# A change to a kernel

A Trainium2 kernel in raw Bass. Each change is traced through the code before it is run; then its result is given, and at the end why.

## The inputs

From the reference program:

~~~python
D_MODEL = 1024
BATCH = 1
SEQ = 512
DEPTH = 1
D_RNN = 1280
RNN_BLOCKS = 10
RNN_BW = D_RNN // RNN_BLOCKS
CONV_W = 4
LRU_C = 8.0
N_HEADS = 8
HEAD_DIM = 128
D_ATT = N_HEADS * HEAD_DIM
KV_RANK = 256
IDX_HEADS = 8
IDX_DIM = 64
TOPK_MAX = 256
Q_BLOCK = 128
IDX_SCALE = IDX_DIM ** -0.5 * IDX_HEADS ** -0.5
ATT_SCALE = HEAD_DIM ** -0.5
N_GROUPS = 4
EXP_PER_GROUP = 8
N_EXPERTS = N_GROUPS * EXP_PER_GROUP
TOP_K_INNER = 2
D_EXPERT = 512
MOE_BLOCK = 128
N_BRANCH = 2
EPS = 1e-6
SPLITS = (D_RNN, D_RNN, D_ATT, KV_RANK, IDX_HEADS * IDX_DIM, IDX_DIM, IDX_HEADS, N_BRANCH * D_MODEL)
D_IN = sum(SPLITS)
DEPTH_2 = 2
GRID_W = 64
NA_HEADS = 8
NA_HEAD_DIM = 64
NA_WIDTH = NA_HEADS * NA_HEAD_DIM
NA_WIN_ROWS = 8
NA_WIN_COLS = 16
NA_COL_BLOCK = NA_WIN_COLS
NA_KEY_COL_BLOCK = 2 * NA_WIN_COLS
DIFF_HEADS = 4
DIFF_HEAD_DIM = 64
DIFF_QK_WIDTH = DIFF_HEADS * 2 * DIFF_HEAD_DIM
DIFF_V_WIDTH = DIFF_HEADS * 2 * DIFF_HEAD_DIM
MLA_HEADS = 8
MLA_NOPE_DIM = 64
MLA_V_DIM = 64
def setup_inputs(seed=0):
    out = dict(first_inputs(seed))
    for name, value in second_inputs(seed + 1).items():
        if name != "x":
            out[name + "_2"] = value
    return out
def setup_inputs(seed=0):
    import zlib
    import numpy as np
    out = dict(_drawn_inputs(seed))
    spreads = {}
    factors = {'b_mod': 3.206,
     'norm1_g': 5.235,
     'conv_b': 6.79,
     'b_rg_a': 8.0,
     'b_rg_x': 8.0,
     'kv_norm_g': 8.0,
     'norm2_g': 7.306,
     'b_group': 7.373,
     'b_expert': 8.0,
     'final_g': 5.48,
     'b_gate_2': 8.0,
     'na_rpb_2': 8.0,
     'diff_lambda_2': 6.224,
     'diff_subln_g_2': 8.0,
     'mla_q_norm_g_2': 8.0,
     'mla_kv_norm_g_2': 8.0,
     'w_mla_qb_2': 5.013,
     'w_mla_kvb_2': 2.988}
    for name, (base, spread) in spreads.items():
        noise = np.random.default_rng([zlib.crc32(name.encode()), seed]).standard_normal(out[name].shape)
        drawn = base * np.exp(spread * noise) if base else spread * noise
        out[name] = __import__('jax').numpy.asarray(drawn.astype(out[name].dtype))
    for name, factor in factors.items():
        out[name] = (out[name] * factor).astype(out[name].dtype)
    return out
~~~

## The kernel

This version passes the check below. Parts that the changes do not touch are left out, as marked.

~~~python
from contextlib import ExitStack
import math
import numpy as np
import concourse.bass as bass
from concourse import mybir
P = 128
SEQ = 512
D = 1024
DC = D // P
NQB = SEQ // P
D_RNN = 1280
RC = D_RNN // P
CONV_W = 4
LRU_C = 8.0
HEADS = 8
KV_RANK = 256
KVC = KV_RANK // P
# ... lines 18 to 33 left out
D_FF = 2816
FFC = D_FF // P
# ... lines 36 to 40 left out
MQ_RANK = 384
MQC = MQ_RANK // P
MLA_QK = 96
NA_SCALE = 64 ** -0.5
DIFF_SCALE = 64 ** -0.5
MLA_SCALE = MLA_QK ** -0.5
NA_KEYS = [(0, 2), (0, 3), (1, 4), (2, 4)]
EARLY = 3
MIXED = ((("o", 0), ("g", 0)), (("o", 1), ("g", 1)), (("o", 2), ("o", 3)), (("o", 4), ("g", 2)), (("o", 5), ("o", 6)), (("o", 7),))
CHUNKS = 16
# ... lines 51 to 53 left out
MOD_SLOTS = 4 * D // P // 2
MG_SLOTS = 2 * D * D // (CHUNKS * P * P)
# ... lines 56 to 66 left out
def stream_plan():
    gates = [(f"{name}{m}", n * CHUNKS) for m in range(MG_SLOTS) for name, n in (("mg", 1), ("mod", MOD_SLOTS // MG_SLOTS))]
# ... lines 69 to 110 left out
class Bank:
    def __init__(self, ps, banks, full, free):
        self.ps, self.banks, self.full, self.free = ps, banks, full, free
        self.made, self.took = 0, 0
    def claim(self, pe):
        if self.made >= 2:
            pe.wait_ge(self.free, self.made - 1)
        b = self.banks[self.made % 2]
        self.made += 1
        return self.ps[:, b, :]
    def take(self, eng):
        b = self.banks[self.took % 2]
        self.took += 1
        eng.wait_ge(self.full, self.took)
        return self.ps[:, b, :]
def build(nc, xT, crow, wmod, wfirst, wlayers, consts, vectors, brow, lamv, rpb, w13, w2, out):
# ... lines 127 to 138 left out
    with ExitStack() as ctx:
# ... lines 140 to 157 left out
        ident, ones = K("ident"), K("ones")
# ... lines 159 to 171 left out
        negmax, rsum, rinv = sm(8), sm(8), sm(8)
# ... lines 173 to 195 left out
        PT = at("PT", 169, [P, NQB, SEQ])
        Bb = at("Bb", 177, [P, SEQ])
        Pb = at("Pb", 183, [P, 3, SEQ])
# ... lines 199 to 218 left out
        v2 = at("v2", 112, [P, NQB, SEQ])
        near = at("near", 120, [P, 2, 10 * P])
        rp = at("rp", 130, [P, 2, 3 * P])
        P2 = at("P2", 137, [P, 4, SEQ])
        PT2 = at("PT2", 145, [P, NQB, SEQ])
        PT2s = [PT2, at("PT2b", 181, [P, NQB, SEQ])]
        o2 = at("o2", 153, [P, 4, SEQ])
# ... lines 226 to 233 left out
        ml_gate = [sg[:, 0, :], sg[:, 1, :], sg3[:], P2[:, 3, :], sqb[:, 0, :], sqb[:, 1, :], acc[:], K("dist")[:, 0:SEQ]]
        cq = at("cq", 137, [P, MQC, SEQ])
        ckv2 = at("ckv2", 143, [P, KVC, SEQ])
# ... lines 237 to 240 left out
        vM = at("vM", 128, [P, NQB, SEQ])
# ... lines 242 to 248 left out
        g_hi = at("g_hi", 96, [P, FFC, SEQ], F32R)
        g_lo = at("g_lo", 140, [P, FFC, SEQ], F32R)
        g_f = at("g_f", 140, [P, FFC, SEQ])
# ... lines 252 to 261 left out
        A = Bank(ps, (0, 1), sem("a_full"), sem("a_free"))
        B = Bank(ps, (2, 3), sem("b_full"), sem("b_free"))
        dve_step, pool_step = sem("dve_step"), sem("pool_step")
# ... lines 265 to 275 left out
        sc_rdy, mx_rdy, exp_done, p_norm, turned, pt_rdy, att_rdy = (
            sem(n) for n in ("sc_rdy", "mx_rdy", "exp_done", "p_norm", "turned", "pt_rdy", "att_rdy"))
# ... lines 278 to 287 left out
        mixed_rows, h2_rdy, b1_rdy, summed, centered, x_rdy = (sem(n) for n in (
            "mixed_rows", "h2_rdy", "b1_rdy", "summed", "centered", "x_rdy"))
# ... lines 290 to 296 left out
        cnt = {"hi": 0, "t_a": 0, "t_d": 0, "sq_a": 0, "sq_d": 0, "sq_p": 0, "nv_a": 0, "nv_d": 0, "nv_p": 0, "dv": 0, "av": 0, "pv": 0}
        plan = {"at": -1, "owed": 0, "mod": 0}
        def after(eng, ins, s, key):
            ins.then_inc(s, 1)
            cnt[key] += 1
            eng.wait_ge(s, cnt[key])
        def chunk(pe, c, n=1):
            slot = c // CHUNKS
            if slot != plan["at"]:
                assert not plan["owed"]
# ... lines 307 to 313 left out
                if q is None:
# ... lines 315 to 318 left out
        def views(c, n=1):
            slot, o = c // CHUNKS, (c % CHUNKS) * P
            q = split_no(slot)
            if q is None:
# ... lines 323 to 328 left out
        def tile(pe, bank, c0, rhs, nk, m=P, wait=None):
            for k in range(nk):
                w = chunk(pe, c0 + k)
                if wait is not None:
                    wait(k)
                ins = pe.matmul(bank, w[:, 0:m], rhs[:, k, :], start=(k == 0), stop=(k == nk - 1))
                if k < nk - 1:
                    said(ins)
            return ins
        def tile3(pe, bank, c0, hi, lo, nk, m=P, wait=None):
            for k in range(nk):
                wh, wl = chunk(pe, c0 + k)
                if wait is not None:
                    wait(k)
                said(pe.matmul(bank, wh[:, 0:m], hi[:, k, :], start=(k == 0), stop=False))
                pe.matmul(bank, wh[:, 0:m], lo[:, k, :], start=False, stop=False)
                ins = pe.matmul(bank, wl[:, 0:m], hi[:, k, :], start=False, stop=(k == nk - 1))
            return ins
        def squares_pe(pe, n):
# ... lines 348 to 350 left out
            for s in range(NQB):
                ins = pe.matmul(b[:, s:s + 1], acc[:, s * P:(s + 1) * P], ones[:, 0:1], start=True, stop=True)
# ... lines 353 to 363 left out
        def squares(act, X, n, wait=None):
            for c in range(n):
                if wait is not None:
# ... lines 367 to 372 left out
        def weights_hi(act, c, ahead=2):
# ... lines 374 to 376 left out
            while cnt["hi"] < min(upto, len(split)) and split[cnt["hi"]] < min(slot + SLOTS - 1, end):
                q, g = cnt["hi"], split[cnt["hi"]]
# ... lines 379 to 381 left out
                act.activation(w_hi[:, q % HI_SLOTS, :], wring[:, g % SLOTS, :], ACT.Copy).then_inc(hi_rdy, 1)
                cnt["hi"] += 1
        def weights_lo(pool, slot):
            q = split_no(slot)
            if q is not None:
# ... lines 387 to 389 left out
        def norm_hi(act, b):
            for c in range(DC):
                cnt["t_a"] += 1
                act.wait_ge(t_rdy, cnt["t_a"])
                act.activation(x_hi[:, c, :], x_lo_f[b[1]][:, c, :], ACT.Identity, bias=b[0][:, c:c + 1]).then_inc(y_hi_rdy, 1)
# ... lines 395 to 409 left out
        def inverse_root(dve, width, eps):
            b = B.take(dve)
            dve.tensor_scalar(n_var, b[:, 0:NQB], 1.0 / width, eps, ALU.mult, ALU.add).then_inc(B.free, 1)
            dve.wait_ge(B.free, B.took)
            dve.reciprocal(n_rec, n_var).then_inc(norm_var, 1)
            cnt["nv_d"] += 1
            dve.wait_ge(norm_rstd, cnt["nv_d"])
            after(dve, dve.tensor_tensor(n_var, n_var, n_inv, ALU.mult), dve_step, "dstep")
            after(dve, dve.tensor_tensor(n_var, n_var, n_inv, ALU.mult), dve_step, "dstep")
            after(dve, dve.tensor_scalar(n_var, n_var, -0.5, 1.5, ALU.mult, ALU.add), dve_step, "dstep")
            dve.tensor_tensor(n_inv, n_inv, n_var, ALU.mult).then_inc(inv_rdy, 1)
        def spread(dve):
            dve.tensor_copy(rstd, B.take(dve)).then_inc(B.free, 1)
            dve.wait_ge(B.free, B.took)
# ... lines 424 to 429 left out
        def add_up(dve, X, c):
            dve.tensor_tensor(acc[:], X[:, 0, :] if c == 1 else acc[:], X[:, c, :], ALU.add).then_inc(summed, 1)
            cnt["sum"] = cnt.get("sum", 0) + 1
            dve.wait_ge(summed, cnt["sum"])
        def center(dve, X):
            b = B.take(dve)
            dve.tensor_scalar(acc[:], b, 1.0 / D, None, ALU.mult).then_inc(B.free, 1)
            dve.wait_ge(B.free, B.took)
# ... lines 438 to 441 left out
        def mean_pe(pe):
            cnt["sum_p"] = cnt.get("sum_p", 0) + DC - 1
            pe.wait_ge(summed, cnt["sum_p"])
            pe.matmul(B.claim(pe), ones, acc[:], start=True, stop=True).then_inc(B.full, 1)
        def normed(dve, X, Y, g, b, turn=False):
            sum_squares(dve, DC)
            inverse_var(dve, D, LN_EPS)
            for c in range(DC):
                after(dve, dve.scalar_tensor_tensor(out=X[:, c, :], in0=X[:, c, :], scalar=g[:, c:c + 1], in1=rstd,
                                                    op0=ALU.mult, op1=ALU.mult), dve_step, "dstep")
# ... lines 452 to 460 left out
        def scale_split(dve, X, to, g, b, rdy, turn=False):
# ... lines 462 to 466 left out
            for c in range(DC):
                y = x_lo_f[to][:, c, :]
                ins = dve.scalar_tensor_tensor(out=X[:, c, :] if turn else y, in0=X[:, c, :], scalar=g[:, c:c + 1], in1=rstd, op0=ALU.mult, op1=ALU.mult)
                if turn:
                    after(dve, ins, dve_step, "dstep")
# ... lines 472 to 486 left out
        A_ATT = A_ROWS = RC + 2 * RC + KVC + 4 + 1 + 1 + RC + 2 * DC + HEADS + HEADS + 2 * NQB + HEADS
        def woven(pe, c0, x, tiles, start, units):
            state = {}
            def fill(i):
                t, u = divmod(i - start, units)
# ... lines 492 to 495 left out
                n = DC // units
# ... lines 497 to 501 left out
                if u == units - 1:
                    ins.then_inc(A.full, 1)
            return fill
        def units_pe(pe, units, ready, Pb=Pb, fill=None):
            U = len(units)
            for i in range(U + 3):
                if i < U:
                    u = units[i]
                    k = cnt["pv"] + i
                    ready(i)
                    if k >= 2:
                        pe.wait_ge(exp_done, k - 1)
                    ins = pe.matmul(ps[:, 4 + k % 2, 0:u["nk"] * P], u["q"], u["k"], start=True, stop=True)
                    ins.then_inc(sc_rdy, 1)
                if fill is not None:
                    fill(i)
# ... lines 518 to 524 stand in the diff
                        ins = pe.transpose(ps[:, 6 + k % 2, j * P:(j + 1) * P], Pb[:, k % 3, j * P:(j + 1) * P], ident)
                    ins.then_inc(turned, 1)
                if i >= 3 and "sum" in units[i - 3]:
                    pe.wait_ge(pt_rdy, cnt["pv"] + i - 2)
                    units[i - 3]["sum"](pe)
            cnt["pv"] += U
        def units_dve(dve, units, Pb=Pb):
            U = len(units)
            def norm(i):
                k = cnt["dv2"] + i
                n = units[i]["nk"] * P
# ... lines 536 to 541 stand in the diff
                dve.wait_ge(sc_rdy, k + 1)
                s = ps[:, 4 + k % 2, 0:n]
                m = negmax[:, k % 4:k % 4 + 1]
                if "bias" in u:
                    b = u["bias"](dve)
                    if k >= 2:
                        dve.wait_ge(exp_done, k - 1)
                    after(dve, dve.scalar_tensor_tensor(out=Lb[:, k % 2, 0:n], in0=s, scalar=u["scale"], in1=b,
                                                        op0=ALU.mult, op1=ALU.add), dve_step, "dstep")
                    dve.reduce_max(m, Lb[:, k % 2, 0:n], AX_X, negate=True).then_inc(mx_rdy, 1)
# ... lines 552 to 568 stand in the diff
                    k = cnt["av2"] + i
                    n = u["nk"] * P
                    act.wait_ge(mx_rdy, k + 1)
# ... lines 572 to 579 stand in the diff
                    u = units[i - 2]
                    k = cnt["av2"] + i - 2
                    act.wait_ge(turned, k + 1)
                    t = ps[:, 6 + k % 2, 0:u["nk"] * P].rearrange("p (j q) -> p j q", q=P)
                    act.activation(PTs[u["h"] % len(PTs)][:, 0:u["nk"], u["qb"] * P:(u["qb"] + 1) * P], t, ACT.Copy).then_inc(pt_rdy, 1)
                if len(PTs) == 2:
                    finished(i)
                if between is not None:
                    between(i)
            cnt["av2"] += U
        cnt.update({"dv2": 0, "av2": 0, "dstep": 0, "astep": 0, "pfix": 0})
        def na_units():
            units, i0 = [], 0
# ... lines 593 to 610 stand in the diff
            cnt["near"] = cnt.get("near", 0) + 1
            dve.wait_ge(near_rdy, cnt["near"])
        def mla_units():
            units = []
# ... lines 615 to 627 stand in the diff
        pair_banks = ((4, 5), (2, 3))
        dsa = []
        for h in range(HEADS):
            for qb in range(NQB):
                dsa.append({"nk": qb + 1, "qb": qb, "h": h, "scale": DSA_SCALE,
                            "q": qT[:, h, qb * P:(qb + 1) * P], "k": kT[:, h, 0:(qb + 1) * P]})
                def bias(dve, h=h, qb=qb):
# ... lines 635 to 637 left out
                    after(dve, dve.scalar_tensor_tensor(
                        out=Bb[:, 0:n], in0=d, scalar=-(2.0 ** (-8.0 * (h + 1) / HEADS)),
                        in1=sel[:, o:o + qb + 1, :].rearrange("p j q -> p (j q)"), op0=ALU.mult, op1=ALU.add),
                        dve_step, "dstep")
                    return Bb[:, 0:n]
                dsa[-1]["bias"] = bias
            def total(pe, h=h):
                b = A.claim(pe)
                for j in range(NQB):
                    ins = pe.matmul(b[:, j * P:SEQ], vS[:, j, h * P:(h + 1) * P], PT[:, j, j * P:SEQ],
# ... lines 648 to 652 left out
        def layer_pe(pe, l):
# ... lines 654 to 658 left out
            def values(c0, wait=None):
                for j in range(NQB):
                    b = A.claim(pe)
                    for k in range(DC):
# ... lines 663 to 669 left out
                        if j == 0 and wait is not None:
                            wait(k)
                        xh, xl = (x[:, k, j * P:(j + 1) * P] for x in xa)
                        said(pe.matmul(b, xh, wh, start=(k == 0), stop=False))
                        pe.matmul(b, xh, wl, start=False, stop=False)
                        ins = pe.matmul(b, xl, wh, start=False, stop=(k == DC - 1))
                    ins.then_inc(A.full, 1)
# ... lines 677 to 682 stand in the diff
            values(base["df_v"])
            def turn(perm, m, n=P):
                pe.wait_ge(A.free, m)
                pe.matmul(B.claim(pe)[0:n, :], perm[0:n, 0:n], raw[0:n, (cnt["rp"]) % 2, :], start=True, stop=True).then_inc(B.full, 1)
                cnt["rp"] += 1
            for m in range(8):
                tile3(pe, A.claim(pe), base["df_qk"] + m * DC, *xa, DC).then_inc(A.full, 1)
                if m >= 1:
                    turn(K("perm_d"), A.made - 1)
            turn(K("perm_d"), A.made)
            pe.wait_ge(B.free, B.made)
            pe.wait_ge(roped, l * 16 + 8)
            U = len(pairs)
            fill = woven(pe, base["df_g"], xa, DC, 1, 2)
            for i in range(U + 3):
                if i < U:
                    h, qb = pairs[i]
                    k = l * U + i
# ... lines 701 to 707 left out
                if 2 <= i < U + 2:
                    k = l * U + i - 2
# ... lines 710 to 712 left out
                    for j in range(NQB):
                        ins = pe.transpose(ps[:, 6 + k % 2, j * P:(j + 1) * P], P2[:, 2 * (k % 2), j * P:(j + 1) * P], ident)
                    ins.then_inc(pair_turned, 1)
                if i >= 3 and pairs[i - 3][1] == NQB - 1:
                    h = pairs[i - 3][0]
                    pe.wait_ge(pair_pt, l * U + i - 2)
                    b = A.claim(pe)
                    for j in range(NQB):
                        ins = pe.matmul(b, v2[:, j, h * P:(h + 1) * P], PT2s[h % 2][:, j, :], start=(j == 0), stop=(j == NQB - 1))
                    ins.then_inc(A.full, 1)
            for m in range(MQC + KVC):
# ... lines 724 to 729 left out
            kr_copied = A.made
            for n, step in enumerate(MIXED):
# ... lines 732 to 736 left out
                if n in (1, 3):
                    squares_pe(pe, (MQC, KVC)[n // 2])
# ... lines 739 to 742 left out
            pe.wait_ge(lat_rdy, (l + 1) * (MQC + KVC))
            for h in range(HEADS):
                tile(pe, A.claim(pe)[0:MLA_QK, :], base["qb"] + h * MQC, cq, MQC, MLA_QK).then_inc(A.full, 1)
                if h >= 1:
                    turn(K("perm_m"), A.made - 1, MLA_QK)
            turn(K("perm_m"), A.made, MLA_QK)
            for h in range(0, HEADS, 2):
                tile(pe, A.claim(pe), base["kvb_k"] + (h // 2) * KVC, ckv2, KVC).then_inc(A.full, 1)
            for s_ in range(NQB):
                b = A.claim(pe)
                for k in range(KVC):
                    ins = pe.matmul(b, ckv2[:, k, s_ * P:(s_ + 1) * P], chunk(pe, base["kvb_v"] + 4 * k, 4), start=(k == 0), stop=(k == KVC - 1))
                    if k < KVC - 1:
                        said(ins)
# ... lines 757 to 762 stand in the diff
                out_tile(base["ml_o"] + 4 * m, 2, m)
            pe.wait_ge(merged_rdy, (l + 1) * 3 * DC)
            for m in range(DC):
# ... lines 766 to 768 left out
            for m in range(FFC):
# ... lines 770 to 772 left out
            for m in range(DC):
                tile3(pe, B.claim(pe), base["ffn_out"] + m * FFC, g_hi, g_lo, FFC,
                     wait=(lambda k: pe.wait_ge(hid_rdy, l * FFC + k + 1)) if m == 0 else None).then_inc(B.full, 1)
            mean_pe(pe)
            norm_pe(pe, DC)
        def layer_act(act, l):
            def copy(to, n=P):
                act.activation(to, A.take(act)[0:n, :], ACT.Copy).then_inc(A.free, 1)
            base = {name: end1 + l * size2 + c for name, c in two.items()}
            def gate(to, branch, m):
                act.activation(to, A.take(act), ACT.Tanh, scale=0.5, bias=half_b[l][:, branch * DC + m:branch * DC + m + 1]).then_inc(A.free, 1)
            def na_gates(i):
                if i >= 6 and i % 4 == 2:
                    gate(uT[:, (i - 6) // 4, :], 0, (i - 6) // 4)
            def na_weights(i):
# ... lines 788 to 792 left out
            def ml_gates(i):
                if 10 <= i <= 26 and i % 4 == 2:
                    gate(ml_gate[i // 4 + 1], 2, i // 4 + 1)
            def ml_weights(i):
                if i in (9, 17, 25):
                    weights_hi(act, base["ml_g"] + (i // 8 - 1) * CHUNKS)
            for j in range(NA_TILES):
                weights_hi(act, end1 + l * size2 + two["na_v"] + (CHUNKS if j == NA_TILES - 1 else 0))
                copy(v2[:, j, :])
# ... lines 802 to 811 stand in the diff
                weights_hi(act, end1 + l * size2 + two["df_v"] + (CHUNKS if s_ == NQB - 1 else 0))
                copy(v2[:, s_, :])
            for m in range(8):
# ... lines 815 to 818 left out
            U = len(pairs)
            for i in range(U + 3):
                if i < U:
                    k = l * U + i
                    if k >= 2:
                        act.wait_ge(pair_turned, k - 1)
                    for a in range(2):
                        act.wait_ge(pair_mx, 2 * k + a + 1)
                        act.activation(P2[:, 2 * (k % 2) + a, :], ps[:, pair_banks[k % 2][a], :], ACT.Exp,
                                       bias=negmax[:, 2 * (k % 2) + a:2 * (k % 2) + a + 1], scale=DIFF_SCALE,
                                       accum_out=rsum[:, 2 * (k % 2) + a:2 * (k % 2) + a + 1]).then_inc(pair_exp, 1)
                if 2 <= i < U + 2:
                    k = l * U + i - 2
                    act.wait_ge(pair_turned, k + 1)
                    h, qb = pairs[i - 2]
                    act.activation(PT2s[h % 2][:, :, qb * P:(qb + 1) * P], ps[:, 6 + k % 2, :].rearrange("p (j q) -> p j q", q=P),
                                   ACT.Copy).then_inc(pair_pt, 1)
                df_gates(i)
                if i >= 3 and pairs[i - 3][1] == NQB - 1:
                    copy(o2[:, pairs[i - 3][0], :])
                if i % 4 == 2:
                    weights_hi(act, base["df_g"] + (i // 4) * CHUNKS)
            act.wait_ge(A.free, A.took)
            squares(act, o2[:, 0:1, :], 1)
            for h in range(4):
                if h + 1 < 4:
                    squares(act, o2[:, h + 1:h + 2, :], 1)
                weights_hi(act, end1 + l * size2 + two["cq"] + h * DC)
                copy(cq[:, h, :] if h < MQC else ckv2[:, h - MQC, :])
                root(act)
            for m in range(4 - MQC, KVC):
# ... lines 850 to 852 left out
            latents_copied = A.took
# ... lines 854 to 857 left out
            squares(act, cq, MQC)
# ... lines 859 to 861 left out
            squares(act, ckv2, KVC)
# ... lines 863 to 871 left out
            act.wait_ge(merged_rdy, (3 * l + 2) * DC)
            for h in range(0, HEADS, 2):
                b = A.take(act)
                act.activation(k96[0:64, h, :], b[0:64, :], ACT.Copy)
# ... lines 876 to 885 stand in the diff
                weights_hi(act, end1 + l * size2 + two["out2"] + m * DC)
            squares(act, hT, DC, lambda c: act.wait_ge(centered, DC + 2 * DC * l + c + 1))
            root(act)
            norm_hi(act, (V(f"ln1_b{l}"), 1))
            for m in range(FFC):
                weights_hi(act, end1 + l * size2 + two["ffn_in"] + 2 * m * DC)
                act.activation(g_f[:, m, :], A.take(act), ACT.Silu).then_inc(A.free, 1)
            for c in range(0, DC * FFC, CHUNKS):
# ... lines 894 to 898 left out
        def layer_dve(dve, l):
            step = lambda ins: after(dve, ins, dve_step, "dstep")
            TT, TS, STT = dve.tensor_tensor, dve.tensor_scalar, dve.scalar_tensor_tensor
            def merge(n, m):
                k = (3 * l + n) * DC + m
                g = (uT[:, m, :], df_gate[:, m, :], ml_gate[m])[n]
                STT(out=g, in0=g, scalar=1.0, in1=B.take(dve), op0=ALU.add, op1=ALU.mult).then_inc(B.free, 1)
                dve.wait_ge(B.free, B.took)
# ... lines 907 to 915 left out
            def heads_split():
                for c in range(4):
                    step(dve.tensor_copy(o_hi[:, c, :], o2[:, c, :]))
                    TT(o_lo[:, c, :], o2[:, c, :], o_hi[:, c, :].bitcast(F32), ALU.subtract).then_inc(o2_rdy, 1)
            def rope(x, to, cos, sin, n=P):
                step(TT(to, x, cos, ALU.mult))
                TT(x, B.take(dve)[0:n, :] if n != 32 else B.take(dve)[64:MLA_QK, :], sin, ALU.mult).then_inc(B.free, 1)
                dve.wait_ge(B.free, B.took)
# ... lines 924 to 932 stand in the diff
            for m in range(8):
                dve.wait_ge(A.free, a + m + 1)
                rope(raw[:, m % 2, :], qk2[:, m, :], K("cos_d"), K("sin_d")).then_inc(roped, 1)
            a += 8
            U = len(pairs)
            def pair(i):
                k = l * U + i
                c = 2 * (k % 2)
                dve.wait_ge(pair_exp, 2 * (k + 1))
                step(dve.reciprocal(rinv[:, c:c + 2], rsum[:, c:c + 2]))
                step(TT(rinv[:, c + 1:c + 2], rinv[:, c + 1:c + 2], lam_neg[:, l:l + 1], ALU.mult))
                step(TS(P2[:, c + 1, :], P2[:, c + 1, :], rinv[:, c + 1:c + 2], None, ALU.mult))
                STT(out=P2[:, c, :], in0=P2[:, c, :], scalar=rinv[:, c:c + 1], in1=P2[:, c + 1, :], op0=ALU.mult, op1=ALU.add).then_inc(pair_norm, 1)
            for i in range(U):
                k = l * U + i
                for q in range(2):
                    c = 2 * (k % 2) + q
                    dve.wait_ge(pair_sc, 2 * k + q + 1)
                    step(dve.reduce_max(negmax[:, c:c + 1], ps[:, pair_banks[k % 2][q], :], AX_X, negate=True))
                    TS(negmax[:, c:c + 1], negmax[:, c:c + 1], DIFF_SCALE, None, ALU.mult).then_inc(pair_mx, 1)
                if i >= 1:
                    pair(i - 1)
            pair(U - 1)
            a += 4 + DC
            for h in range(4):
# ... lines 958 to 961 left out
                STT(out=o2[:, h, :], in0=o2[:, h, :], scalar=subg[:, l:l + 1], in1=rstd, op0=ALU.mult, op1=ALU.mult).then_inc(o_rdy, 1)
            dve.wait_ge(A.free, a)
            a += MQC + KVC + 1 + EARLY
            dve.wait_ge(o_rdy, 4 * (l + 1))
            heads_split()
            for n, parts in enumerate(MIXED):
# ... lines 968 to 970 left out
                if n in (1, 3):
                    sum_squares(dve, (MQC, KVC)[n // 2])
                    inverse_root(dve, (MQ_RANK, KV_RANK)[n // 2], EPS)
                elif n in (2, 4):
                    X, c_n, g = ((cq, MQC, V(f"mq_g{l}")), (ckv2, KVC, V(f"mkv_g{l}")))[n // 4]
# ... lines 976 to 980 left out
            TT(t, B.take(dve)[64:MLA_QK, :], K("sin_m")[64:MLA_QK, :], ALU.mult).then_inc(B.free, 1)
            step(TT(x, x, K("cos_m")[64:MLA_QK, :], ALU.mult))
            dve.wait_ge(B.free, B.took)
            TT(x, x, t, ALU.add).then_inc(kr_rdy, 1)
            dve.wait_ge(kr_rdy, l + 1)
            dve.tensor_copy(k96[64:MLA_QK, :, :], krT[64:MLA_QK, :].unsqueeze(1).broadcast_to((32, HEADS, SEQ))).then_inc(keys_rdy, 1)
            for h in range(HEADS):
                dve.wait_ge(A.free, a + h + 1)
# ... lines 989 to 997 stand in the diff
                for m in range(DC):
                    STT(out=hT[:, m, :], in0=x_hi[:, m, :].bitcast(F32), scalar=DN_ALPHA, in1=B.take(dve), op0=ALU.mult, op1=ALU.add).then_inc(B.free, 1)
                    dve.wait_ge(B.free, B.took)
# ... lines 1001 to 1006 left out
            for m in range(FFC):
                dve.wait_ge(A.free, a + m + 1)
                TT(g_f[:, m, :], B.take(dve), g_f[:, m, :], ALU.mult).then_inc(B.free, 1)
                dve.wait_ge(B.free, B.took)
                step(dve.tensor_copy(g_hi[:, m, :], g_f[:, m, :]))
                TT(g_lo[:, m, :], g_f[:, m, :], g_hi[:, m, :].bitcast(F32), ALU.subtract).then_inc(hid_rdy, 1)
            a += FFC
            assert a == A2 + (l + 1) * A_LAYER, (a, A2, A_LAYER)
            residual(1)
            center(dve, hT)
            if l < LAYERS - 1:
                normed_split(dve, hT, 0, V(f"ln2_g{l}"), V(f"ln2_b{l}"))
# ... lines 1019 to 1025 stand in the diff
        def _(sp):
            for q in range(4):
                if q == 1:
                    sp.dma_start(vec[:], vectors).then_inc(vec_in, 16)
# ... lines 1030 to 1042 left out
            def part13(p, a, src):
                for j in range(4):
                    if not (isinstance(p, int) and p == 0):
                        sp.wait_ge(used13[a], 4 * p + j - 3)
                    sp.dma_start(mring[:, 6 * a + j, :], src(j)).then_inc(part_in[6 * a + j], 16)
            def part2(p, a, src):
                for j in range(2):
# ... lines 1050 to 1053 left out
                    sp.dma_start(mring[:, 6 * a + 4 + j, :], src(j)).then_inc(part_in[6 * a + 4 + j], 16)
            assert router == 4
# ... lines 1056 to 1086 left out
        def _(pool):
# ... lines 1088 to 1094 left out
            def better_root(n):
                step = lambda ins: after(pool, ins, pool_fix, "pfix")
# ... lines 1097 to 1102 left out
            between = one["ckv"] // CHUNKS + 2
            for slot in range(n_slots1):
                for n in {between: (0, 1), between + 1: (2, 3), between + 2: (4, 5, 6), between + 3: (7, 8), between + 4: (9,)}.get(slot, ()):
# ... lines 1106 to 1142 left out
            for l in range(LAYERS):
# ... lines 1144 to 1148 left out
                def near_bias(h):
# ... lines 1150 to 1157 left out
                    for n, (lo, hi) in enumerate(NA_KEYS):
                        w = hi - lo
                        ins = pool.tensor_tensor(
                            near[:, h % 2, i0 * P:(i0 + w) * P].rearrange("p (t r c) -> p t r c", r=GRID_ROWS, c=16),
                            rp[:, h % 2, (lo - n + 1) * P:(hi - n + 1) * P].rearrange("p (t r c) -> p t r c", r=GRID_ROWS, c=16),
# ... lines 1163 to 1176 left out
        def _(act):
# ... lines 1178 to 1186 left out
            for n in range(RC):
                weights_hi(act, one["xr"] + n * DC)
                act.activation(xr[:, n, CONV_W - 1:CONV_W - 1 + SEQ], A.take(act), ACT.Copy).then_inc(A.free, 1)
            def decay(n):
                act.wait_ge(gate_s, n + 1)
                act.activation(xr[:, n, 0:SEQ], lru_a[:, n, :], ACT.Tanh, scale=0.5).then_inc(gate_t, 1)
            for n in range(RC):
# ... lines 1194 to 1196 left out
                act.activation(lru_t[:, n % 2, 0, :], A.take(act), ACT.Sigmoid, bias=V("b_rg_a")[:, n:n + 1]).then_inc(A.free, 1)
                act.activation(lru_t[:, n % 2, 1, :], A.take(act), ACT.Tanh, scale=0.5, bias=hbx[:, n:n + 1]).then_inc(A.free, 1)
# ... lines 1199 to 1202 left out
            for n in range(RC):
                act.activation(lru_a[:, n, :], lru_a[:, n, :], ACT.Exp, scale=-1.0).then_inc(decay_rdy, 1)
# ... lines 1205 to 1211 left out
            def gelu(n):
# ... lines 1213 to 1215 left out
                act.activation(lru_t[:, n % 2, 2, :], A.take(act), ACT.Gelu_apprx_tanh).then_inc(A.free, 1)
            parts = [(ckv[:, c, :], SEQ, 1.0) for c in range(KVC)] + [(qi[:, m, :], SEQ, 1.0) for m in range(4)]
            parts += [(ki[:], SEQ, 1.0), (wi_s, NQB * IDX_HEADS, IDX_SCALE)]
            for n, (to, width, scale) in enumerate(parts):
                square_root(n)
                weights_hi(act, one["ckv"] + n * DC)
                act.activation(to, A.take(act)[:, 0:width], ACT.Copy, scale=scale).then_inc(A.free, 1)
            act.wait_ge(A.free, A.took)
# ... lines 1224 to 1227 left out
            squares(act, ckv, KVC)
            root(act)
            act.wait_ge(gh_rdy, RC)
            for m in range(2 * DC):
                weights_hi(act, one[f"mg{m // 2}"] + (m % 2) * DC)
                to = mixT if m < DC else gb
                act.activation(to[:, m % DC, :], A.take(act), ACT.Sigmoid).then_inc(A.free, 1)
            act.wait_ge(ckv_rdy, KVC)
# ... lines 1236 to 1244 left out
            for h in range(HEADS):
                weights_hi(act, one["q"] + h * DC)
                act.activation(qT[:, h, :], A.take(act), ACT.Copy).then_inc(A.free, 1)
            weights_hi(act, one["uk"])
            for h in range(HEADS):
                act.activation(kT[:, h, :], A.take(act), ACT.Copy).then_inc(A.free, 1)
            for s in range(NQB):
                for n in range(2):
                    act.activation(vS[:, s, n * SEQ:(n + 1) * SEQ], A.take(act), ACT.Copy).then_inc(A.free, 1)
            def att_out(u):
                b = A.take(act)
                act.activation(a_hi[:, u["h"], :], b, ACT.Copy)
                act.activation(qT[:, u["h"], :], b, ACT.Copy).then_inc(A.free, 1)
            units_act(act, dsa, att_out)
# ... lines 1259 to 1262 left out
            for r in range(NQB):
                for n in range(2):
                    act.activation(u_tok[:, r, n * SEQ:(n + 1) * SEQ], A.take(act), ACT.Copy).then_inc(A.free, 1)
# ... lines 1266 to 1268 left out
            act.activation(T("ge"), T("gd"), ACT.Exp).then_inc(gl_exp, 1)
            act.wait_ge(e_diff, 1)
            act.activation(T("ex"), T("d"), ACT.Exp).then_inc(e_exp, 1)
# ... lines 1272 to 1276 left out
            def y_out(p, a):
# ... lines 1278 to 1280 left out
                act.activation(ysb[:, a, :], ps[:, 5 + a, :], ACT.Copy).then_inc(y_done[a], 1)
# ... lines 1282 to 1313 left out
            act.activation(lam_two[:, 0:4], lam_prod[:, 0:4], ACT.Exp).then_inc(lam_exp, 1)
# ... lines 1315 to 1318 left out
        def _(dve):
            dve.wait_ge(vec_in, 16)
            step = lambda ins: after(dve, ins, dve_step, "dstep")
            dve.wait_ge(c_silu, 1)
            def mod_tile(w, m):
                return dve.scalar_tensor_tensor(out=w, in0=w, scalar=1.0, in1=csil, op0=ALU.mult, op1=ALU.mult, accum_out=mod[:, m:m + 1])
# ... lines 1325 to 1360 left out
            after(dve, dve.tensor_scalar(hsp, hsp, LRU_C, None, ALU.mult), dve_step, "dstep")
# ... lines 1362 to 1365 left out
                after(dve, dve.tensor_scalar(rnn[:, n, :], xr[:, n, 0:SEQ], cw[:, n:n + 1], cb[:, n:n + 1], ALU.mult, ALU.add), dve_step, "dstep")
# ... lines 1367 to 1376 left out
                after(dve, dve.tensor_scalar(t[:, 1, :], t[:, 1, :], 0.5, 0.5, ALU.mult, ALU.add), dve_step, "dstep")
# ... lines 1378 to 1439 left out
            after(dve, dve.tensor_scalar(sel[:, 0, :], c0, MASKED / OUT_OF_SIGHT, None, ALU.mult), dve_step, "dstep")
# ... lines 1441 to 1458 left out
            for m in range(DC):
                dve.wait_ge(A.free, a_free_gr + RC + m + 1)
                dve.tensor_tensor(mixT[:, m, :], B.take(dve), mixT[:, m, :], ALU.mult).then_inc(B.free, 1)
# ... lines 1462 to 1465 left out
            for m in range(DC):
                dve.tensor_tensor(gb[:, m, :], B.take(dve), gb[:, m, :], ALU.mult).then_inc(B.free, 1)
                dve.wait_ge(B.free, B.took)
                after(dve, dve.tensor_tensor(mixT[:, m, :], mixT[:, m, :], gb[:, m, :], ALU.add), dve_step, "dstep")
                after(dve, dve.tensor_copy(mix_hi[:, m, :], mixT[:, m, :]), dve_step, "dstep")
# ... lines 1471 to 1486 left out
            dve.tensor_copy(T("lg"), B.take(dve)[:, 0:NQB * (GROUPS + EXPERTS)]).then_inc(B.free, 1)
            dve.wait_ge(B.free, B.took)
# ... lines 1489 to 1541 left out
            dve.wait_ge(B.free, B.took)
# ... lines 1543 to 1641 left out
        def _(pe):
# ... lines 1643 to 1688 left out
            pe.wait_ge(ckv_rdy, KVC)
            for m in range(HEADS):
                tile(pe, A.claim(pe), one["uk"] + m * KVC, ckv, KVC).then_inc(A.full, 1)
# ... lines 1692 to 1700 left out
            units_pe(pe, dsa, lambda i: (pe.wait_ge(ix_rel, NQB * IDX_HEADS), pe.wait_ge(A.free, A.made)) if i == 0 else None)
# ... lines 1702 to 1736 left out
            pe.wait_ge(A.free, A.made)
            pe.wait_ge(B.free, B.made)
# ... lines 1739 to 1808 left out
def _chunks(w, nk=None):
# ... lines 1810 to 1857 left out
    for n_, (lo, hi) in enumerate(NA_KEYS):
# ... lines 1859 to 1908 left out
        qb = i["w_mla_qb_2"][l].reshape(MQ_RANK, HEADS, MLA_QK)
# ... lines 1910 to 1961 left out
~~~

## The check

Each version is built for the chip and then run in the instruction-level simulator with its race detector on. The run must end, and the outputs must be finite and agree with the reference within bounds. A version can fail by a data race, a semaphore race, a deadlock, NaN or inf, wrong values, a read of memory that it has not written, or a refusal by the build. The simulator fills memory that was never written with NaN and refuses most reads of bytes that still belong to an earlier tile.

## Change 1, to the kernel above

~~~diff
--- before.py
+++ after.py
@@ -518,7 +518,10 @@
                 if 2 <= i < U + 2:
                     u = units[i - 2]
                     k = cnt["pv"] + i - 2
-                    pe.wait_ge(p_norm, k + 1)
+                    if "summed" in u:
+                        pe.wait_ge(exp_done, k + 1)
+                    else:
+                        pe.wait_ge(p_norm, k + 1)
                     if k >= 2:
                         pe.wait_ge(pt_rdy, k - 1)
                     for j in range(u["nk"]):
@@ -536,6 +539,12 @@
                 dve.wait_ge(exp_done, k + 1)
                 after(dve, dve.reciprocal(rinv[:, k % 4:k % 4 + 1], rsum[:, k % 4:k % 4 + 1]), dve_step, "dstep")
                 dve.tensor_scalar(Pb[:, k % 3, 0:n], Pb[:, k % 3, 0:n], rinv[:, k % 4:k % 4 + 1], None, ALU.mult).then_inc(p_norm, 1)
+            def divide(h):
+                r = 64 * (h % 2)
+                b = B.take(dve)
+                after(dve, dve.reciprocal(o2[r:r + 64, h // 2, :], b[64 - r:P - r, :]), dve_step, "dstep")
+                dve.tensor_tensor(o2[r:r + 64, h // 2, :], b[r:r + 64, :], o2[r:r + 64, h // 2, :], ALU.mult).then_inc(B.free, 1)
+                dve.wait_ge(B.free, B.took)
             for i, u in enumerate(units):
                 k = cnt["dv2"] + i
                 n = u["nk"] * P
@@ -552,17 +561,25 @@
                 else:
                     after(dve, dve.reduce_max(m, s, AX_X, negate=True), dve_step, "dstep")
                     dve.tensor_scalar(m, m, u["scale"], None, ALU.mult).then_inc(mx_rdy, 1)
-                if i >= 1:
+                if i >= 1 and "summed" not in u:
                     norm(i - 1)
-            norm(U - 1)
+                if i >= 6 and i % 4 == 2 and "summed" in u:
+                    divide(u["h"] - 1)
+            if "summed" in u:
+                divide(u["h"])
+            else:
+                norm(U - 1)
             cnt["dv2"] += U
-        def units_act(act, units, sums, Pb=Pb, PTs=(PT,), gates=None, between=None):
+        def units_act(act, units, sums, Pb=Pb, PTs=(PT,), gates=None, between=None, pv_before=None):
             U = len(units)
             def finished(i):
                 if gates is not None:
                     gates(i)
                 if i >= 3 and "sum" in units[i - 3]:
-                    sums(units[i - 3])
+                    if sums is not None:
+                        sums(units[i - 3])
+                    else:
+                        act.wait_ge(B.full, pv_before + units[i - 3]["h"] + 1)
             for i in range(U + 3):
                 if i < U:
                     u = units[i]
@@ -572,8 +589,11 @@
                     if k >= 3:
                         act.wait_ge(turned, k - 2)
                     src, sc = (Lb[:, k % 2, 0:n], 1.0) if "bias" in u else (ps[:, 4 + k % 2, 0:n], u["scale"])
-                    act.activation(Pb[:, k % 3, 0:n], src, ACT.Exp, bias=negmax[:, k % 4:k % 4 + 1], scale=sc,
-                                   accum_out=rsum[:, k % 4:k % 4 + 1]).then_inc(exp_done, 1)
+                    if "summed" in u:
+                        act.activation(Pb[:, k % 3, 0:n], src, ACT.Exp, bias=negmax[:, k % 4:k % 4 + 1], scale=sc).then_inc(exp_done, 1)
+                    else:
+                        act.activation(Pb[:, k % 3, 0:n], src, ACT.Exp, bias=negmax[:, k % 4:k % 4 + 1], scale=sc,
+                                       accum_out=rsum[:, k % 4:k % 4 + 1]).then_inc(exp_done, 1)
                 if len(PTs) == 1:
                     finished(i)
                 if 2 <= i < U + 2:
@@ -593,18 +613,19 @@
             for h in range(HEADS):
                 r, i0 = 64 * (h % 2), 0
                 for n, (lo, hi) in enumerate(NA_KEYS):
-                    units.append({"nk": hi - lo, "qb": n, "h": h, "scale": NA_SCALE,
+                    units.append({"nk": hi - lo, "qb": n, "h": h, "scale": NA_SCALE, "summed": True,
                                   "q": qk2[r:r + 64, h // 2, n * P:(n + 1) * P], "k": qk2[r:r + 64, 4 + h // 2, lo * P:hi * P],
                                   "bias": lambda dve, h=h, a=i0, b=i0 + hi - lo, n=n: (
                                       wait_near(dve, h) if n == 0 else None, near[:, h % 2, a * P:b * P])[1]})
                     i0 += hi - lo
                 def total(pe, h=h, r=r):
-                    b = A.claim(pe)
+                    b = B.claim(pe)
                     for n, (lo, hi) in enumerate(NA_KEYS):
                         for j in range(lo, hi):
-                            ins = pe.matmul(b[r:r + 64, n * P:(n + 1) * P], v2[:, j, h * 64:(h + 1) * 64],
-                                            PT2s[h % 2][:, j - lo, n * P:(n + 1) * P], start=(j == lo), stop=(j == hi - 1))
-                    ins.then_inc(A.full, 1)
+                            x = PT2s[h % 2][:, j - lo, n * P:(n + 1) * P]
+                            pe.matmul(b[r:r + 64, n * P:(n + 1) * P], v2[:, j, h * 64:(h + 1) * 64], x, start=(j == lo), stop=(j == hi - 1))
+                            ins = pe.matmul(b[64 - r:P - r, n * P:(n + 1) * P], ones[:, 0:64], x, start=(j == lo), stop=(j == hi - 1))
+                    ins.then_inc(B.full, 1)
                 units[-1]["sum"] = total
             return units
         def wait_near(dve, h):
@@ -615,13 +636,14 @@
             for h in range(HEADS):
                 r = 64 * (h % 2)
                 for qb in range(NQB):
-                    units.append({"nk": NQB, "qb": qb, "h": h, "scale": MLA_SCALE,
+                    units.append({"nk": NQB, "qb": qb, "h": h, "scale": MLA_SCALE, "summed": True,
                                   "q": q96[0:MLA_QK, h, qb * P:(qb + 1) * P], "k": k96[0:MLA_QK, h, :]})
                 def total(pe, h=h, r=r):
-                    b = A.claim(pe)
+                    b = B.claim(pe)
                     for j in range(NQB):
-                        ins = pe.matmul(b[r:r + 64, :], vM[:, j, h * 64:(h + 1) * 64], PT2[:, j, :], start=(j == 0), stop=(j == NQB - 1))
-                    ins.then_inc(A.full, 1)
+                        pe.matmul(b[r:r + 64, :], vM[:, j, h * 64:(h + 1) * 64], PT2[:, j, :], start=(j == 0), stop=(j == NQB - 1))
+                        ins = pe.matmul(b[64 - r:P - r, :], ones[:, 0:64], PT2[:, j, :], start=(j == 0), stop=(j == NQB - 1))
+                    ins.then_inc(B.full, 1)
                 units[-1]["sum"] = total
             return units
         pairs = [(h, qb) for h in range(4) for qb in range(NQB)]
@@ -677,6 +699,7 @@
             values(base["na_v"], lambda k: pe.wait_ge(x_rdy, 2 * DC * l + k + 1))
             for m in range(8):
                 tile3(pe, A.claim(pe), base["na_qk"] + m * DC, *xa, DC).then_inc(A.full, 1)
+            assert B.made == B2 + l * B_LAYER, (B.made, B2)
             units_pe(pe, na_units(), lambda i: pe.wait_ge(A.free, A.made) if i == 0 else None, P2, woven(pe, base["na_g"], xa, DC, 3, 4))
             for m in range(DC):
                 out_tile(base["na_o"] + 4 * m, 0, m)
@@ -757,6 +780,7 @@
                 ins.then_inc(A.full, 1)
             pe.wait_ge(roped, l * 16 + 16)
             pe.wait_ge(keys_rdy, l + 1)
+            assert B.made == B2 + l * B_LAYER + B_MLA, (B.made - B2, B_MLA)
             units_pe(pe, mla_units(), lambda i: pe.wait_ge(A.free, A.made) if i == 0 else None, P2,
                      woven(pe, base["ml_g"], xa, DC - EARLY, 7, 4))
             for m in range(DC):
@@ -802,10 +826,7 @@
             for m in range(8):
                 weights_hi(act, end1 + l * size2 + two["na_qk"] + m * DC)
                 copy(qk2[:, m, :])
-            def na_out(u):
-                r = 64 * (u["h"] % 2)
-                act.activation(o2[r:r + 64, u["h"] // 2, :], A.take(act)[r:r + 64, :], ACT.Copy).then_inc(A.free, 1)
-            units_act(act, na_units(), na_out, P2, PT2s, na_gates, na_weights)
+            units_act(act, na_units(), None, P2, PT2s, na_gates, na_weights, B2 + l * B_LAYER)
             for m in (0, 4):
                 weights_hi(act, base["na_o"] + 4 * m)
             for s_ in range(NQB):
@@ -876,10 +897,7 @@
                 act.activation(k96[0:64, h + 1, :], b[64:P, :], ACT.Copy).then_inc(A.free, 1)
             for s_ in range(NQB):
                 copy(vM[:, s_, :])
-            def mla_out(u):
-                r = 64 * (u["h"] % 2)
-                act.activation(o2[r:r + 64, u["h"] // 2, :], A.take(act)[r:r + 64, :], ACT.Copy).then_inc(A.free, 1)
-            units_act(act, mla_units(), mla_out, P2, (PT2,), ml_gates, ml_weights)
+            units_act(act, mla_units(), None, P2, (PT2,), ml_gates, ml_weights, B2 + l * B_LAYER + B_MLA)
             for m in (0, 4):
                 weights_hi(act, base["ml_o"] + 4 * m)
             for m in range(DC):
@@ -924,9 +942,9 @@
                 return TT(to, to, x, ALU.add)
             a = A2 + l * A_LAYER
             units_dve(dve, na_units(), P2)
-            a += 4 + 8 + HEADS + DC
+            a += 4 + 8 + DC
+            heads_split()
             dve.wait_ge(A.free, a)
-            heads_split()
             for m in range(DC):
                 merge(0, m)
             a += 4
@@ -989,9 +1007,9 @@
                 rope(raw[0:MLA_QK, h % 2, :], q96[0:MLA_QK, h, :], K("cos_m")[0:MLA_QK, :], K("sin_m")[0:MLA_QK, :], MLA_QK).then_inc(roped, 1)
             a += HEADS + HEADS // 2 + NQB
             units_dve(dve, mla_units(), P2)
-            a += HEADS + DC - EARLY
+            a += DC - EARLY
+            heads_split()
             dve.wait_ge(A.free, a)
-            heads_split()
             for m in range(DC):
                 merge(2, m)
             def residual(where):
@@ -1019,7 +1037,10 @@
             else:
                 normed(dve, hT, hT, V(f"ln2_g{l}"), V(f"ln2_b{l}"))
         A2 = RC + 2 * RC + KVC + 4 + 1 + 1 + RC + 2 * DC + HEADS + HEADS + 2 * NQB + HEADS + 2 * NQB
-        A_LAYER = 4 + 8 + HEADS + DC + 4 + 8 + 4 + DC + MQC + KVC + 1 + HEADS + HEADS // 2 + NQB + HEADS + DC + FFC
+        A_LAYER = 4 + 8 + DC + 4 + 8 + 4 + DC + MQC + KVC + 1 + HEADS + HEADS // 2 + NQB + DC + FFC
+        B2 = 2 + DC + 2 + DC + DC + 2 + 1 + 1 + DC + 2 + 1 + 2
+        B_MLA = HEADS + DC + 8 + 2 * 4 + DC + 2 * 2 + 1 + HEADS
+        B_LAYER = B_MLA + HEADS + DC + DC + 3 + FFC + DC + 3
         cnt["rp"] = 0
         block = ctx.enter_context(nc.Block())
         @block.sync
~~~

### Trace

1. Hunks in order.
- `units_pe`: for "summed" units the transpose waits `exp_done` k+1 instead of `p_norm`.
- `units_dve`: new `divide(h)`, with `B.take`, `o2` and `B.free`. `norm` is skipped for summed units.
- `units_act`: new argument `pv_before`. With `sums=None`, act waits `B.full`. For "summed" units the exp loses `accum_out`.
- `na_units` and `mla_units`: the totals move from banks A (0,1) to B (2,3), and gain a ones matmul into the other 64 partitions.
- `layer_pe`: two asserts on `B.made`.
- `layer_act`: `na_out` and `mla_out` are removed.
- `layer_dve`: `HEADS` leaves the `a` counts, and `heads_split()` moves above `wait_ge(A.free, a)`.
- Constants `A_LAYER`, `B2`, `B_MLA` and `B_LAYER`.

2. Does anything still need `p_norm` increments? The printed waiter is `units_pe`. The dsa units run first, k=0..31, lack "summed", and still call `norm`. All later units are summed, so their missing increments starve no printed wait. The pool lines around `near_bias` (1144-1157) are left out and are not altered.

3. Does the transpose read finished data? For "summed" units `act.activation(Pb[:, k % 3, 0:n], ...).then_inc(exp_done, 1)` is now the only writer of `Pb`. PE waits k+1, so unit k is written. Reuse: act at k waits `turned` k-2, so transpose k-3 is complete and slot k%3 is free.

4. `norm` also held DVE back through `exp_done`. What protects `negmax[k%4]` and `Lb[k%2]` now?
- NA: the bias path waits `exp_done` k-1 before writing Lb, so exps 0..k-2 are done. Lb slot k-2 and negmax slot k-4 are free.
- MLA has no bias. DVE waits `sc_rdy` k+1, and PE issued score k only after `exp_done` k-1. Exp k-4 is therefore done through PE. The two negmax operations per unit are chained by `after`.
- Score banks 4+k%2: PE at k waits exp k-2, which itself waited `mx_rdy` k-1, after DVE read that bank. No two engines meet there.

5. Total in bank B, head 0 (r=0). v2 goes to `b[0:64]` and ones to `b[64:128]`. Head 1 (r=64) swaps them. The two groups alternate with `start=(j == lo)` in one bank. The Trainium skill's PSUM page says `first_mm` clears bits per bank × written quadrant. Quadrants 0-1 and 2-3 are disjoint, so neither group clears the other. For NA, n=1's start clears the bits of n=0's columns, but n=0 is already complete and data is not cleared. Both matmuls use the whole 128-row contraction, so they are not different row tiles.

6. Is the arithmetic right? PT2 holds keys on partitions and queries along free. ones.T @ PT2 sums over keys and repeats the sum on 64 rows. `mean_pe` followed by scaling with 1/D shows that ones holds 1.0. The P columns per n cover exactly lo..hi. The maximum is subtracted, so an exp near 1 exists in each row and the sum is not zero. Dividing after PV equals dividing before it.

7. Operand legality in `divide`. The reciprocal reads PSUM partitions 64-r and writes SBUF at r, both starts 0 or 64 with 64 partitions. Reading a shifted start already occurs on act with `b[64:P, :]` into `k96[0:64]`; on DVE both operands are ordinary start addresses. The multiply has one PSUM input and one SBUF input, so the limit of one PSUM tensor input holds. The reciprocal is waited for with `after`, so the same-engine read-after-write is closed. `B.free` rides on the multiply, after both PSUM reads.

8. DVE schedule by hand. i=6: u["h"]=1, divide(0). i=10: divide(1). i=30: u["h"]=7, divide(6). After the loop comes divide(7). That gives eight divides for eight totals. PE performs total h at i=4h+6: 6, 10, ..., 34.
- Trip 6, can this lock? DVE first gives `mx_rdy` for unit 6, then waits `B.full`. PE at 6: score 6 needs exp 4, transpose of unit 4 needs exp 4, total 0 needs `pt_rdy` of unit 3, which act gave at i=5. None depends on divide(0).
- Act at 6 needs the mx of unit 6 (given), the gate tile completed by PE's fill at 6, `turned` for unit 4, then `B.full`. PE reaches that total without act finishing trip 6.
- B.claim for total 2 waits for the divide of total 0, which DVE did at its i=6.
- Last: PE total 7 at i=34 needs the copy of unit 31, at act i=33; divide(7) follows. No cycle.

9. PT reuse. MLA has one PT2: `finished(i)` precedes the copy, so at i=6 act waits `B.full` of total 0 before copying unit 4 (head 1). PE places transpose 4 before total 0 and never waits for that copy there. NA alternates two buffers and waits at the same i, before head h+2's copy. The threshold is `pv_before + h + 1`. Only PE's in-order matmuls raise `B.full`, so no other engine can meet that wait.

10. Are the constants right? From the printed layer: NA totals 8, na_o 8, turns 8, four diff heads at 2 = 8, df_o tiles 8, two latent norms 4, kr turn 1, q turns 8. The sum is 53. `B_MLA` = 8+8+8+8+8+4+1+8 = 53. Then totals 8, ml_o 8, out2 8, mean with norm 3, FFN 22, ffn_out 8, mean with norm 3: 60. `B_LAYER` = 53+8+8+8+3+22+8+3 = 113. These agree.
`B2` = 45 covers claims mostly in left-out lines. Printed pieces (two DC rounds of gates, one router take) fit its terms, but the full count cannot be formed. A wrong value would trip the assert at build.

11. A counts. Each section loses 8 claims and 8 takes on A. `a += 4 + 8 + DC` drops HEADS, as does `DC - EARLY`, and `A_LAYER` drops 2·HEADS. `assert a == A2 + (l + 1) * A_LAYER` still balances. The gates alone now alternate A: tile t starts at i=3+4t, and its claim needs gate t-2, done at act i=6+4(t-2), earlier.

12. `heads_split` before the A wait: does it read an unfinished `o2`, or overwrite live bytes? All writes of o2 are now DVE's, and divide ends with `dve.wait_ge(B.free, B.took)`. For `o_hi`/`o_lo`, whose addresses are left out, divide(7) saw `B.full` of the last total. PE matmuls complete in order, so PE's earlier reads are over. Act's PT copies precede it through `pt_rdy`. Only act's last NA gate, into `uT[:, 7, :]`, and weight copies may still run; `merge` reads the gate after the retained A wait. In MLA the last gate is at act i=26, before the final PT copy.

13. The first write of o2 moves from act to DVE at the same i=6 point. Earlier o2 readers, the diff `squares` on act, precede DVE's own STT rewrite, and g_f/g_lo of the previous layer are drained through residual's B takes. `P2[:, 3, :]` as ml_gate[3] is outside the three Pb slots.

14. Weighing. No printed line gives a race, lock or wrong value. Remaining risks are the unseen B2 total and the unseen pool waits near `near_bias`. The riskiest new access is DVE reading both halves of a B bank and writing `o2`, closed by `eng.wait_ge(self.full, self.took)` and by `B.free` on the multiply. The forecast is a pass.

Verdict before the run: it passes the check (chance of passing: 83 in 100).

### Result

The version passed the check.

## Why change 1 passed

A near version failed with a data race:

~~~text
RaceCondition: Single-core race (core 0)
READ(uT_50) without proper synchronization with prior op WRITE(uT_50) which is Activation instruction #570, but this READ is only synchronized with Activation instructions through #569.
Prior Instruction I-3123 : ACT Activation wait:S[a_full]>=124 out=[dt.float32@uT_50_set+3584:[[4096, 128], [1, 512]]] in=[dt.float32@ps_set+512:[[4096, 128], [1, 512]], dt.float32@small_56_set+269:[[448, 128], [1, 1]], 0.5, 0] func=ActivationFunctionType.Tanh  update:S[a_free]++1
[cut]
~~~

From that version to this one:

~~~diff
--- before.py
+++ after.py
@@ -945,4 +945,5 @@
             a += 4 + 8 + DC
             heads_split()
+            dve.wait_ge(A.free, a)
             for m in range(DC):
                 merge(0, m)
@@ -1009,4 +1010,5 @@
             a += DC - EARLY
             heads_split()
+            dve.wait_ge(A.free, a)
             for m in range(DC):
                 merge(2, m)
~~~

The easiest place to break is the wait on `A.free`. The removed `na_out` copy used to follow the last gate on act, and its A count came before the merges. Now the last NA total goes through B and says nothing about the last gate.

In `na_gates`, trips 6, 10, ..., 34 write `uT[:, 0, :]` to `uT[:, 7, :]`. Act's last PT copy is at i=33. The only act result that the printed lines of PE's total 7 wait for is that copy, so `divide(7)` and `heads_split()` can finish while the gate of i=34 is still running. `merge(0, 7)` reads `uT[:, 7, :]`.

What orders it is `dve.wait_ge(A.free, a)`. `A2` is 104, and 104+4+8+8 = 124, the value the last gate raises.

The near version lacks that wait. Its message names this gate: Tanh, `uT_50_set+3584` = 7·512, `a_full>=124`, and a reader synchronized only through Activation #569 while the writer is #570. That the reader is `merge(0, 7)` is likely, since the message does not print it.

The deciding rule comes from the code and message: a read of another engine's result needs a wait that covers its producer, for example through the producer's own increment or that of a later compute instruction in the same engine's order. The simulator pass settles nothing about the chip.

The trace in hindsight. The forecast was right. Step 12 decided it: it found that "Only act's last NA gate, into `uT[:, 7, :]`" and weight copies may still run, and that `merge` reads the gate after the retained A wait. The near message names that gate as the writer, and the added wait before the merges fits `merge` as the reader. Recounting `B2` = 45, `B_MLA` = 53, `B_LAYER` = 113 and the eight divides finds them right. Two sentences of the trace are too broad. Step 12 says that all writes of o2 are now DVE's, but act still writes it in the diff section with `copy(o2[:, pairs[i - 3][0], :])`; the sentence holds only for the NA and MLA totals. Step 11 gives `i=3+4t` as the start of a gate tile, which is NA's; MLA's tiles start at 7+4t and their gates run at 10+4t, and the same conclusion holds. The open doubt about `B2` in steps 10 and 14 is settled, because the assert held at build. Step 10 rested on left-out claims and step 2 on left-out pool lines. Step 14 ranked the B bank read above this wait, which the near run shows to be the thinner spot.

To carry over. When a result moves from one bank pair and its semaphore to another, check what else the old semaphore's count was ordering, here the gate copies that share A, and keep the wait that covers the last of them before its reader.
